# A change to a kernel

A Trainium2 kernel in raw Bass. Each change is traced through the code before it is run; then its result is given, and at the end why.

## The inputs

From the reference program:

~~~python
D_MODEL = 1024
BATCH = 1
SEQ = 256
DEPTH = 2
GRID_W = 64
CTX_LEN = 256
D_FF = ((8 * D_MODEL // 3 + 255) // 256) * 256
HALF_STEP = 0.5
N_MOD = 9
RMS_EPS = 1e-6
NEG_INF = -1e30
CONV_CH = D_MODEL // 4
CONV_K = 3
POOL_CH = D_MODEL // 4
POOL_WINDOWS = (2, 4, 8, 16)
POOL_GROUP = POOL_CH // 4
NA_HEAD_DIM = 64
NA_CH = D_MODEL // 2
NA_HEADS = NA_CH // NA_HEAD_DIM
NA_KH_MAX = 8
NA_KW = 16
NA_QC = 16
NA_KB = NA_QC + NA_KW - 1
D_MIX = CONV_CH + POOL_CH + NA_CH
OFF_B = CONV_CH
OFF_C = 2 * CONV_CH
OFF_P = 3 * CONV_CH
OFF_Q = 3 * CONV_CH + POOL_CH
OFF_K = OFF_Q + NA_CH
OFF_V = OFF_K + NA_CH
D_IN = OFF_V + NA_CH
DEPTH_2 = 1
D_MIX_2 = D_MODEL
RET_HEADS = 4
RET_DK = 128
RET_DV = 128
RET_CHUNK = 128
NSA_HEADS = 8
NSA_KV_GROUPS = 2
NSA_HPG = NSA_HEADS // NSA_KV_GROUPS
NSA_DH = 64
CMP_LEN = 32
CMP_STRIDE = 16
CMP_HID = 256
SEL_BLOCK = 64
SEL_TOPN = 16
WINDOW = 512
Q_BLOCK = 128
FORCED_SCORE = 1e9
ROPE_THETA = 10000.0
PEER_HEADS = 8
PEER_NKEYS = 128
def setup_inputs(seed=0):
    out = dict(first_inputs(seed))
    for name, value in second_inputs(seed + 1).items():
        if name != "x":
            out[name + "_2"] = value
    return out
def setup_inputs(seed=0):
    import zlib
    import numpy as np
    out = dict(_drawn_inputs(seed))
    spreads = {}
    factors = {'b_mod': 3.187,
     'norm_g': 4.059,
     'rpb': 8.0,
     'b_ada_2': 3.094,
     'g_norm_mix_2': 7.786,
     'pe_cmp_k_2': 8.0,
     'pe_cmp_v_2': 7.004,
     'w_cmp_k1_2': 3.443,
     'b_cmp_k1_2': 8.0,
     'w_cmp_k2_2': 3.182,
     'b_cmp_v1_2': 41.377,
     'g_norm_ffn_2': 6.626,
     'g_norm_final_2': 7.736}
    for name, (base, spread) in spreads.items():
        noise = np.random.default_rng([zlib.crc32(name.encode()), seed]).standard_normal(out[name].shape)
        drawn = base * np.exp(spread * noise) if base else spread * noise
        out[name] = __import__('jax').numpy.asarray(drawn.astype(out[name].dtype))
    for name, factor in factors.items():
        out[name] = (out[name] * factor).astype(out[name].dtype)
    return out
~~~

## The kernel

This version passes the check below. Parts that the changes do not touch are left out, as marked.

~~~python
from contextlib import ExitStack
import numpy as np
import concourse.bass as bass
from concourse import mybir
F32 = mybir.dt.float32
F32R = mybir.dt.float32r
U32 = mybir.dt.uint32
ALU = mybir.AluOpType
ACT = mybir.ActivationFunctionType
AX = mybir.AxisListType.X
P = 128
D = 1024
KT = D // P
S = 256
T2 = 2 * S
LAYERS = 2
D_FF = 2816
FT = D_FF // P
N_MOD = 9
LAYER_UNITS = N_MOD * KT // 2
ROWS = 32
MOD_UNITS = LAYERS * LAYER_UNITS + 6 * KT // 2
# ... lines 23 to 32 left out
CH_B, CH_C, CH_POOL, CH_Q, CH_K = 2, 4, 6, 8, 12
NA_H, DH = 8, 64
# ... lines 35 to 40 left out
NSA_H, NSA_G = 8, 2
CMP_LEN, CMP_STRIDE = 32, 16
NCB = (S - CMP_LEN) // CMP_STRIDE + 1
# ... lines 44 to 47 left out
    at = 0
# ... lines 49 to 58 left out
    at = 0
# ... lines 60 to 67 left out
        self.sem, self.base = sem, base
    def at(self, n):
        return n + self.base
class Signal:
    def __init__(self, ctx, nc, name):
        self.sem = ctx.enter_context(nc.semaphore(name))
        self.base = 0
    def at(self, n):
        return n + self.base
    def passed(self, n):
        self.base += n
    def take(self, n):
        span = Span(self.sem, self.base)
        self.base += n
        return span
class Stream:
# ... lines 84 to 94 left out
    def take(self, n):
        view = Units(self, self.g0)
        self.g0 += n
        return view
    def used_at(self, k):
        return 2 * k + 2 * (self.g0 + 1)
    def round(self, act, c, j, halves=(0, 1)):
        g = self.g0 + j
        for i in halves:
# ... lines 104 to 109 left out
            nc.scalar.activation(self.hi[:, g % 2, h], self.ring[:, g % NS, h], ACT.Copy).then_inc(self.rounded, 1)
# ... lines 111 to 131 left out
    def load(self, eng, lo, hi):
        hi = min(hi, self.total)
        first = 0
        for src, n in self.segments:
            a, b = max(lo, first), min(hi, first + n)
            if a < b:
# ... lines 138 to 144 left out
                for g in range(a + NS * cycles, b):
                    if g >= NS:
                        eng.wait_ge(self.split, 2 * (g - NS + 1))
                    eng.dma_start(self.ring[:, g % NS, :], src[g - first]).then_inc(self.loaded[g % NS], 16)
# ... lines 149 to 183 left out
class Chip:
    def __init__(self, ctx, nc, dram):
        def sb(name, shape, dt=F32):
            return ctx.enter_context(nc.sbuf_tensor(name, shape, dt))
        def sig(name):
            return Signal(ctx, nc, name)
        self.nc, self.dram, self.extra = nc, dram, {}
        self.bank = [ctx.enter_context(nc.psum_tensor(f"bank{b}", [P, 512], F32)) for b in range(8)]
# ... lines 192 to 204 left out
        self.squared, self.summed, self.rooted = sig("squared"), sig("summed"), sig("rooted")
        self.gathered, self.inverted, self.rstd_there = sig("gathered"), sig("inverted"), sig("rstd_there")
        self.silued, self.first_summed, self.y_there, self.ratio = sig("silued"), sig("first_summed"), sig("y_there"), sig("ratio")
        self.warm, self.norms = sb("warm", [P, 8]), 0
        self.evicted, self.biased, self.x2_there = sig("evicted"), sig("biased"), sig("x2_there")
        self.scaled, self.h_ready = sig("scaled"), sig("h_ready")
        self.dve_step, self.act_step, self.pool_step = sig("dve_step"), sig("act_step"), sig("pool_step")
        self.table, self.loaded_x, self.constants = sig("table"), sig("loaded_x"), sig("constants")
        self.product, self.copied, self.added = sig("product"), sig("copied"), sig("added")
        self.silu_done, self.gated = sig("silu_done"), sig("gated")
        self.mod_loaded = [sig("mod_loaded0"), sig("mod_loaded1")]
        self.hot0, self.hot1, self.spread, self.kept = sig("hot0"), sig("hot1"), sig("spread"), sig("kept")
        self.columns_there = sig("columns_there")
        self.mod_first = [sig(f"mod_first{n}") for n in range(4)]
        self.mod_step, self.mod_summed = sig("mod_step"), sig("mod_summed")
        self.mod_rounded, self.mod_split = sig("mod_rounded"), sig("mod_split")
        self.mod_moved, self.mod_turned = sig("mod_moved"), sig("mod_turned")
# ... lines 222 to 224 left out
        self.nmax, self.rsum = sb("nmax", [P, 4]), sb("rsum", [P, 4])
        self.gates = sb("gates", [P, 2, 24])
        self.nmax4, self.rsum4 = sb("nmax4", [P, 4, 2]), sb("rsum4", [P, 4, 2])
        self.iota = sb("iota", [P, P])
        self.split_in = sig("split_in")
        self.ffn_step = sig("ffn_step")
# ... lines 231 to 237 stand in the diff
    def col(self, name, at=0, n=None):
        lo, size = COLS[name]
        return self.cols[:, lo + at:lo + (size if n is None else at + n)]
    def take(self, ctx, width, words):
        sb = lambda name, shape, dt: ctx.enter_context(self.nc.sbuf_tensor(f"{name}_{width}", shape, dt))
        self.hi, self.lo = sb("operand_hi", [P, KT, width], F32R), sb("operand_lo", [P, KT, width], F32R)
        self.arena, self.words = sb("arena", [P, words], F32), words
    def take_more(self, ctx, name, words=0, **more):
        sb = lambda n, shape, dt: ctx.enter_context(self.nc.sbuf_tensor(f"{n}_{name}", shape, dt))
# ... lines 247 to 263 left out
A_Y = A_H
# ... lines 265 to 275 left out
A_FFN = A_GATE + 2 * T2 - A_WORDS
# ... lines 277 to 280 left out
class OldNorm:
    def __init__(self, chip, x, h, root, rstd, gain, shift, groups, width, split=True):
        self.chip, self.x, self.h, self.root, self.rstd = chip, x, h, root, rstd
        self.gain, self.shift, self.groups, self.t = gain, shift, groups, width
# ... lines 285 to 288 left out
    def scalar_root(self, act):
# ... lines 290 to 293 left out
        nc.scalar.activation(self.root[:, 0:t], c.bank[7][:, 0:t], ACT.Sqrt, bias=self.chip.eps[:, 0:1], scale=1.0 / D)\
            .then_inc(c.rooted.sem, 1)
    def scalar_scale(self, act):
        c, nc = self.chip, self.chip.nc
        for kt in range(KT):
            act.wait_ge(c.scaled.sem, c.scaled.at(kt + 1))
            for g, (lo, hi) in enumerate(self.groups):
                shift = 0.0 if self.shift is None else self.shift(kt, g)
                last = nc.scalar.activation(self.h[:, kt, lo:hi], self.h[:, kt, lo:hi], ACT.Identity,
                                            bias=shift, scale=self.gain(kt, g))
# ... lines 304 to 347 left out
class Norm:
    def __init__(self, chip, x, h, gain, shift, groups, after=None, first=0, spare=3, adds=KT - 2):
        self.chip, self.x, self.h, self.gain, self.shift = chip, x, h, gain, shift
        self.groups, self.width, self.after, self.first, self.spare = groups, groups[-1][1], after, first, spare
# ... lines 352 to 362 left out
        at = self.warm_at
# ... lines 364 to 369 left out
    def gather(self, dve, kt):
# ... lines 371 to 374 left out
        nc.vector.tensor_tensor(self.h[:, 0, 0:t], self.h[:, 0, 0:t], self.h[:, kt, 0:t], ALU.add).then_inc(self.gathered.sem, 1)
# ... lines 376 to 410 left out
    def scale(self, dve, kt, g):
# ... lines 412 to 440 left out
class DoubleNorm(Norm):
# ... lines 442 to 449 left out
    def sum(self, pe, kt):
        c, nc = self.chip, self.chip.nc
        pe.wait_ge(self.squared.sem, self.squared.at(kt + 1))
        for b in range(S // P):
            last = nc.tensor.matmul(c.bank[7][:, 2 * b:2 * b + 2], self.h[:, kt, b * P:(b + 1) * P], c.one_gain[:, kt, :],
                                    start=(kt == 0 and b == 0), stop=(kt == KT - 1 and b == S // P - 1))
        if kt == KT - 1:
            last.then_inc(self.summed.sem, 1)
# ... lines 458 to 490 left out
class Start:
    def __init__(self, chip, stream, norm):
        self.chip, self.norm = chip, norm
# ... lines 494 to 499 left out
        self.first_summed, self.copied, self.turned = chip.first_summed.take(self.n), chip.copied.take(self.n), chip.turned.take(self.n)
    def sync(self, sp):
        chip, d = self.chip, self.chip.dram
# ... lines 503 to 507 left out
        chip, nc, d = self.chip, self.chip.nc, self.chip.dram
# ... lines 509 to 522 left out
    def tensor(self, pe):
        chip, nc = self.chip, self.chip.nc
        def turn(l):
            pe.wait_ge(self.copied.sem, self.copied.at(l + 1))
# ... lines 527 to 529 left out
            last.then_inc(self.turned.sem, 1)
# ... lines 531 to 533 left out
        for l in range(self.n):
            pe.wait_ge(chip.mod_first[l % self.slots].sem, 16 * (l // self.slots + 1))
            if l >= 2:
                pe.wait_ge(self.copied.sem, self.copied.at(l - 1))
# ... lines 538 to 546 left out
    def scalar(self, act):
        chip, nc = self.chip, self.chip.nc
# ... lines 549 to 557 left out
        for l in range(self.n):
            act.wait_ge(self.first_summed.sem, self.first_summed.at(l + 1))
            if l >= 2:
                act.wait_ge(self.turned.sem, self.turned.at(l - 1))
            nc.scalar.activation(self.sums[0:2, l % 2, :], chip.bank[l % 2][0:2, 0:256], ACT.Copy)\
                .then_inc(self.copied.sem, 1)
        for j in range(2):
            self.units.round(act, 0, j)
    def vector(self, dve):
        chip, nc = self.chip, self.chip.nc
        dve.wait_ge(self.loaded_x.sem, self.loaded_x.at(16))
        self.norm.invert(dve)
        dve.wait_ge(self.turned.sem, self.turned.at(self.n))
        for b in range(2):
            dst = chip.mod_sums[:, 0:self.n, :].rearrange("p u (g b) -> p u g b", b=2)[:, :, :, b]
            src = chip.bank[2][:, 0:4 * self.n].rearrange("p (u b g) -> p u b g", b=2, g=2)[:, :, b, :]
# ... lines 574 to 578 left out
class Modulation:
    def __init__(self, chip, first, n, groups, early=0):
        self.chip, self.first, self.n, self.groups, self.early = chip, first, n // 2, groups, early
# ... lines 582 to 589 left out
        self.moved, self.turned = (s.take(1 + (early > 0)) for s in (chip.mod_moved, chip.mod_turned))
        self.rounded, self.halved, self.summed = (s.take(self.n) for s in (chip.mod_rounded, chip.mod_split, chip.mod_summed))
    def load(self, pool, i, j):
        for u in range(2):
            src = self.chip.dram["w_mods"][2 * (2 * i + j) + (self.first + u)].rearrange("p (k n) -> p k n", k=KT)
            pool.dma_start(self.w[:, j, u, :, :], src).then_inc(self.loaded[j].sem, 16)
# ... lines 596 to 598 left out
    def gpsimd(self, pool):
        c, nc = self.chip, self.chip.nc
        def take(i, j):
            d = 2 * i + j
            pool.wait_ge(self.rounded.sem, self.rounded.at(d + 1))
            if d:
                pool.wait_ge(self.summed.sem, self.summed.at(d))
            n = 512 * self.groups
            nc.gpsimd.tensor_tensor(self.lo[:, 0:n], self.flat(j), self.hi[:, 0:n].bitcast(F32), ALU.subtract)\
                .then_inc(self.halved.sem, 1)
# ... lines 609 to 618 left out
    def accumulate(self, dve, d, quarter):
# ... lines 620 to 625 left out
        for kt in (2 * quarter, 2 * quarter + 1):
            for g in range(self.groups):
                w = self.w[:, j, :, kt, :]
                acc = self.acc[:, j, g, :].rearrange("p (u n) -> p u n", u=2)
                scale = c.silu_c[:, kt, g:g + 1] if self.groups == 2 else c.silu_c2[:, kt:kt + 1]
# ... lines 631 to 636 left out
    def round(self, act, d):
# ... lines 638 to 641 left out
        nc.scalar.activation(self.hi[:, 0:512 * self.groups], self.flat(d % 2), ACT.Copy).then_inc(self.rounded.sem, 1)
    def sum(self, pe, d):
        c, nc = self.chip, self.chip.nc
        pe.wait_ge(self.halved.sem, self.halved.at(d + 1))
        for g in range(self.groups):
            row = self.groups * d + g
            pick = self.pick[:, ROWS - 1 - row:2 * ROWS - 1 - row]
            out = c.bank[6 + (d < self.early)][0:ROWS, :]
            final = d in (self.early - 1, self.n - 1) and g == self.groups - 1
            nc.tensor.matmul(out, pick, self.hi[:, g * 512:(g + 1) * 512], start=(d in (0, self.early) and g == 0), stop=False)
            last = nc.tensor.matmul(out, pick, self.lo[:, g * 512:(g + 1) * 512], start=False, stop=final)
        last.then_inc(self.summed.sem, 1)
    def move(self, act, upto):
        c, nc = self.chip, self.chip.nc
        act.wait_ge(self.summed.sem, self.summed.at(upto))
        nc.scalar.activation(self.rows[:, :], c.bank[6 + (upto == self.early)][0:ROWS, :], ACT.Copy).then_inc(self.moved.sem, 1)
    def turn(self, pe, upto):
        c, nc = self.chip, self.chip.nc
        pe.wait_ge(self.moved.sem, self.moved.at(1 if upto == self.early or not self.early else 2))
# ... lines 661 to 663 left out
        last.then_inc(self.turned.sem, 1)
    def collect(self, dve, lo, hi):
        c, nc = self.chip, self.chip.nc
        dve.wait_ge(self.turned.sem, self.turned.at(1 if hi == self.early or not self.early else 2))
        for g in range(self.groups):
            src = c.bank[6 + (hi == self.early)][:, 0:4 * ROWS].rearrange("p (u b d g) -> p g d u b", u=2, b=2, g=self.groups)
# ... lines 670 to 673 left out
def finish_mod(chip, dve, layer, lo, hi):
# ... lines 675 to 677 left out
    for b in range(2):
        src = chip.mod_sums[:, u0 + lo * KT // 2:u0 + hi * KT // 2, :].rearrange("p u (g b) -> p u g b", b=2)[:, :, :, b]
        bias = chip.col("b_mod", layer * N_MOD * KT + lo * KT + b, (hi - lo) * KT - b)[:, ::2]
# ... lines 681 to 692 left out
def finish_mod2(chip, dve):
    nc = chip.nc
    src = chip.mod_sums[:, LAYERS * LAYER_UNITS:MOD_UNITS, 0:2]
# ... lines 696 to 703 left out
def norm1(chip, layer, i, width, after=None, first=0, spare=3):
# ... lines 705 to 712 left out
    chip.take_more(ctx, name, A_FFN, hidden_hi=part, hidden_lo=part, mod_hi=mod, mod_lo=mod)
class Ffn:
    def __init__(self, chip, stream, layer, which, norm, work=None, finish=None, gate_first=False, mixed_in=None):
        self.chip, self.layer, self.which, self.norm, self.t = chip, layer, which, norm, norm.width
# ... lines 717 to 739 left out
        chip, units, work, t = self.chip, self.units, self.work, self.t
# ... lines 741 to 745 left out
        for n0, nh, u0, r0, d0, more in self.parts:
# ... lines 747 to 776 left out
        chip, nc, units, work, t = self.chip, self.chip.nc, self.units, self.work, self.t
# ... lines 778 to 780 left out
        for n0, nh, u0, r0, d0, more in self.parts:
# ... lines 782 to 810 left out
        chip, nc, units, work, t = self.chip, self.chip.nc, self.units, self.work, self.t
# ... lines 812 to 814 left out
        for n0, nh, u0, r0, d0, more in self.parts:
# ... lines 816 to 853 left out
class MixIn:
    def __init__(self, chip, stream, layer, last, norm, ffn):
        self.chip, self.layer, self.last, self.norm, self.ffn = chip, layer, last, norm, ffn
        self.hi, self.lo = chip.hi, chip.lo
        self.u, self.v = chip.part(A_U, 16, T2), chip.part(A_V, 4, 512)
        self.bias = chip.part(A_BIAS, NA_H * BIAS_ROWS * GRID)
        self.width = [S if last and n < CH_K else T2 for n in range(16)]
        self.units = stream.take(20)
        self.table, self.evicted, self.biased = chip.table.take(48), chip.evicted.take(20), chip.biased.take(1)
    def sync(self, sp):
        chip, d = self.chip, self.chip.dram
# ... lines 865 to 867 left out
        sp.dma_start(self.bias, d["rel_bias"][self.layer]).then_inc(self.table.sem, 16)
# ... lines 869 to 871 left out
    def gpsimd(self, pool):
        chip, nc = self.chip, self.chip.nc
        pool.wait_ge(self.table.sem, self.table.at(48))
        pool.wait_ge(self.evicted.sem, self.evicted.at(4))
        for half in range(2):
            b = self.bias[half * GRID:(half + 1) * GRID, :].rearrange("p (r k) -> p r k", k=GRID)
# ... lines 878 to 888 left out
    def tensor(self, pe):
        chip, nc, units, hi, lo = self.chip, self.chip.nc, self.units, self.hi, self.lo
        self.norm.sums(pe)
        self.norm.spread(pe)
        for n in range(0, 16):
            if n >= 4:
                pe.wait_ge(self.evicted.sem, self.evicted.at(n - 3))
            t = self.width[n]
# ... lines 897 to 899 left out
            elif n > 1:
# ... lines 901 to 906 left out
                    mm = product(nc, chip.bank[4 + tt][:, :], [((hi[:, kt, q], lo[:, kt, q]), w)],
                                 start=(kt == 0), stop=(kt == KT - 1))
                mm.then_inc(units.used, 1)
    def scalar(self, act):
        chip, nc, units = self.chip, self.chip.nc, self.units
        self.norm.root(act)
        self.norm.round(act)
# ... lines 914 to 920 stand in the diff
            units.round(act, 0, 18 + n)
        act.wait_ge(units.used, units.used_at(19))
        for tt in range(4):
            nc.scalar.activation(self.v[:, tt, :], chip.bank[4 + tt][:, :], ACT.Copy).then_inc(self.evicted.sem, 1)
    def vector(self, dve):
        self.norm.invert(dve)
        self.norm.operands(dve)
        for n in range(20):
            self.units.subtract(dve, 0, n + 2)
class Mix:
    def __init__(self, chip, layer, last, mix_in):
        self.chip, self.layer, self.mix_in = chip, layer, mix_in
        self.u, self.v, self.y = chip.part(A_U, 16, T2), chip.part(A_V, 4, 512), chip.part(A_Y, KT, T2)
        self.bias = chip.part(A_BIAS, NA_H, BIAS_ROWS * GRID)
        self.sc, self.pt = chip.part(A_SC, 4, 512), chip.part(A_PT, 8, 4 * P)
        self.ng = ng = 1 if last else 2
        self.t = ng * S
        self.z = chip.part(A_POOL, ng, S + 2)
        self.acc, self.tmp = chip.part(A_POOL + 544, ng, S), chip.part(A_POOL + 1088, ng, S)
        self.wide = S + 16
# ... lines 941 to 948 stand in the diff
        return (0, T2) if g == 0 else (S, T2)
    def score_bank(self, w):
        return (0, 1, 6, 7)[w % 4]
    def turned_probs(self, n, j, kt):
        return self.pt[:, 4 * (n % 2) + kt, :].rearrange("p (j q) -> p j q", j=2)[:, j, :]
    def sync(self, sp):
        pass
    def gpsimd(self, pool):
        chip, nc, layer, u, y, ng, t = self.chip, self.chip.nc, self.layer, self.u, self.y, self.ng, self.t
# ... lines 958 to 963 left out
        for b in range(2):
# ... lines 965 to 968 left out
            for k in (1, 2):
                step(eng.tensor_scalar(tmp, z[:, :, k:k + S], w(k), None, ALU.mult))
                step(eng.tensor_tensor(acc, acc, tmp, ALU.add))
            step(eng.tensor_tensor(y[:, b, 0:t].rearrange("p (g s) -> p g s", s=S), acc, uu(CH_B), ALU.mult))
        wide, a, c = self.wide, self.a, self.c
        for b in range(2):
# ... lines 975 to 978 left out
            src, dst = a, c
            for n in range(2 + 2 * b):
                gap, at = 1 << n, (2 << n) - 1
                step(eng.tensor_tensor(dst[:, :, at:wide], src[:, :, at:wide], src[:, :, at - gap:wide - gap], ALU.add))
                src, dst = dst, src
                if n >= 2 * b:
                    half, lo = n - 2 * b, 8 + gap - 1
                    q = slice(64 * half, 64 * half + 64)
                    inv = chip.extra["pool_inv"][q, b, :].unsqueeze(1).to_broadcast([64, ng, S])
                    step(eng.tensor_tensor(out[q, :, :], src[q, :, lo:lo + S], inv, ALU.mult))
            step(eng.tensor_tensor(out, out, vv, ALU.subtract))
        eng.sem_inc(self.mixed.sem, 1)
    def tensor(self, pe):
        chip, nc, items, keys = self.chip, self.chip.nc, self.items, self.keys
# ... lines 993 to 1000 stand in the diff
                po, q0 = 64 * (h % 2), g * S + qt * P
                nc.tensor.matmul(chip.bank[self.score_bank(w)][:, 0:hi - lo], u[po:po + 64, CH_Q + h // 2, q0:q0 + P],
                                 u[po:po + 64, CH_K + h // 2, lo:hi], start=True, stop=True)\
                    .then_inc(self.scored.sem, 1)
        def transposes(w):
            g, h, qt = items[w]
            pe.wait_ge(self.probs.sem, self.probs.at(w + 1))
            if w >= 2:
                pe.wait_ge(self.copied.sem, self.copied.at(w - 1))
            for kt in range((keys(g)[1] - keys(g)[0]) // P):
                mm = nc.tensor.transpose(chip.bank[2 + w % 2][:, kt * P:(kt + 1) * P],
                                         sc[:, w % 4, kt * P:(kt + 1) * P], chip.ident[:, :])
            mm.then_inc(self.turned.sem, 1)
        def values(n, part):
            g, _, _ = items[4 * n]
# ... lines 1016 to 1018 left out
            if part == 0:
                pe.wait_ge(self.copied.sem, self.copied.at(4 * n + 4))
                if n >= 2:
                    pe.wait_ge(self.moved.sem, self.moved.at(n - 1))
            for j in range(2):
                h = items[4 * n + j][1]
                mm = nc.tensor.matmul(chip.bank[4 + n % 2][64 * j:64 * j + 64, 0:S],
                                      v[:, part + 4 - nkt, h * DH:(h + 1) * DH], self.turned_probs(n, j, part),
                                      start=(part == 0), stop=(part == nkt - 1))
            if part == nkt - 1:
                mm.then_inc(self.product.sem, 1)
        pe.wait_ge(evicted.sem, evicted.at(16))
        scores(0)
# ... lines 1032 to 1040 stand in the diff
            values(len(items) // 4 - 1, part)
        pe.wait_ge(self.mixed.sem, self.mixed.at(1))
        for b in range(2):
            mm = nc.tensor.matmul(chip.bank[6 + b][:, 0:t], chip.extra["pool_w"][:, b, :], y[:, 2 + b, 0:t],
                                  start=True, stop=True)
        mm.then_inc(self.product.sem, 1)
    def scalar(self, act):
        chip, nc, items, keys = self.chip, self.chip.nc, self.items, self.keys
        y, sc, pt, t = self.y, self.sc, self.pt, self.t
# ... lines 1050 to 1058 stand in the diff
            n = w // 4
            act.wait_ge(self.turned.sem, self.turned.at(w + 1))
            if n >= 2:
                act.wait_ge(self.product.sem, self.product.at(n - 1))
            at = S * (w % 2) + P * qt
            nc.scalar.activation(pt[:, 4 * (n % 2):4 * (n % 2) + nkt, at:at + P],
                                 chip.bank[2 + w % 2][:, 0:nkt * P].rearrange("p (k q) -> p k q", q=P), ACT.Copy)\
                .then_inc(self.copied.sem, 1)
        def move(n):
            g, h, _ = items[4 * n]
# ... lines 1069 to 1080 stand in the diff
        move(len(items) // 4 - 1)
        act.wait_ge(self.product.sem, self.product.at(len(items) // 4 + 1))
        for b in range(2):
            nc.scalar.activation(y[:, 2 + b, 0:t], chip.bank[6 + b][:, 0:t], ACT.Copy,
                                 scale=chip.col("pool_scale", self.layer * 2 + b, 1)).then_inc(self.y_there.sem, 1)
    def vector(self, dve):
        chip, nc, items, keys = self.chip, self.chip.nc, self.items, self.keys
        sc, bias = self.sc, self.bias
        def scale(w):
            g, h, qt = items[w]
# ... lines 1091 to 1108 stand in the diff
            n = keys(g)[1] - keys(g)[0]
            dve.wait_ge(self.exped.sem, self.exped.at(w + 1))
            r = chip.rsum[:, w % 4:w % 4 + 1]
            in_order(dve, chip.dve_step, nc.vector.reciprocal(r, r))
            nc.vector.tensor_scalar(sc[:, w % 4, 0:n], sc[:, w % 4, 0:n], r, None, ALU.mult).then_inc(self.probs.sem, 1)
        dve.wait_ge(self.mix_in.biased.sem, self.mix_in.biased.at(1))
        scale(0)
        scale(1)
        for w in range(len(items)):
            if w + 2 < len(items):
                scale(w + 2)
            normalise(w)
class AddProduct:
    def __init__(self, chip, stream, x, y, gate, groups, mix=None):
        self.chip, self.x, self.y, self.gate, self.groups, self.mix = chip, x, y, gate, groups, mix
        self.hi, self.lo, self.t = chip.hi, chip.lo, groups[-1][1]
        self.units = stream.take(KT)
        self.copied, self.split_in, self.added = chip.copied.take(KT), chip.split_in.take(KT), chip.added.take(KT)
# ... lines 1127 to 1132 left out
        chip, units, t = self.chip, self.units, self.t
# ... lines 1134 to 1139 left out
    def scalar(self, act):
# ... lines 1141 to 1143 left out
        for kt in range(KT):
            nc.scalar.activation(self.hi[:, kt, 0:t], self.y[:, kt, 0:t], ACT.Copy).then_inc(self.copied.sem, 1)
# ... lines 1146 to 1151 left out
    def vector(self, dve):
        chip, nc, units, t = self.chip, self.chip.nc, self.units, self.t
        for kt in range(KT):
            dve.wait_ge(self.copied.sem, self.copied.at(kt + 1))
            nc.vector.tensor_tensor(self.lo[:, kt, 0:t], self.y[:, kt, 0:t], self.hi[:, kt, 0:t].bitcast(F32), ALU.subtract)\
                .then_inc(self.split_in.sem, 1)
        for n in range(KT):
# ... lines 1159 to 1162 left out
            for g, (lo, hi) in enumerate(self.groups):
                last = nc.vector.scalar_tensor_tensor(self.x[:, n, lo:hi], chip.bank[n % 4][:, lo:hi], self.gate(n, g),
                                                      self.x[:, n, lo:hi], ALU.mult, ALU.add)
# ... lines 1166 to 1170 left out
B_Y = B_VS + 512
# ... lines 1172 to 1178 left out
B_SC, B_PTS, B_PTC = B_HID + 128, B_HID + 128 + 2048, B_HID + 128 + 2048 + 1536
B_C = B_PTC + 2048
# ... lines 1181 to 1189 left out
class Proj:
    def __init__(self, chip, stream, norm):
        self.chip, self.norm = chip, norm
# ... lines 1193 to 1212 left out
        chip, nc, units, hi, lo = self.chip, self.chip.nc, self.units, self.hi, self.lo
# ... lines 1214 to 1222 left out
        for i, width in enumerate((512, 2 * P + 24)):
# ... lines 1224 to 1232 left out
    def scalar(self, act):
        chip, nc, units, u = self.chip, self.chip.nc, self.units, self.u
        self.norm.root(act)
        self.norm.round(act)
        for k in range(N_PROJ // 2):
# ... lines 1238 to 1240 left out
            if k == 0:
                nc.scalar.activation(u[:, 0, :], chip.bank[0][:, 0:S], ACT.Copy)
                nc.scalar.activation(u[:, 1, :], chip.bank[6][:, 0:S], ACT.Copy).then_inc(self.evicted.sem, 1)
# ... lines 1244 to 1263 left out
    at, n = TAB[name]
    return chip.part(B_TAB + at, *(shape or (n,)))
def stage_rope(chip):
    nc, u = chip.nc, chip.part(B_U, N_PROJ, S)
    pairs = [(n, min(n + 2, ROPE_ALL)) for n in range(0, ROPE_ALL, 2)]
    with nc.Block() as block:
        @block.tensor
        def _(pe):
            for k, (lo, hi) in enumerate(pairs):
# ... lines 1273 to 1275 left out
                mm.then_inc(chip.turned.sem, 1)
        @block.vector
        def _(dve):
            for k, (lo, hi) in enumerate(pairs):
# ... lines 1280 to 1284 left out
                dve.wait_ge(chip.turned.sem, chip.turned.at(k + 1))
# ... lines 1286 to 1289 left out
def stage_retention(chip):
# ... lines 1291 to 1296 left out
    with nc.Block() as block:
        @block.tensor
        def _(pe):
            def scores(h):
                if h >= 2:
                    pe.wait_ge(chip.probs.sem, chip.probs.at(h - 1))
                q, k, b = u[:, R_Q + h, :], u[:, R_K + h, :], chip.bank[h % 2]
                nc.tensor.matmul(b[:, 0:S], k[:, 0:P], q, start=True, stop=True)
                nc.tensor.matmul(b[:, S:384], k[:, P:S], q[:, P:S], start=True, stop=True).then_inc(chip.scored.sem, 1)
            scores(0)
            for h in range(RET_H):
                if h + 1 < RET_H:
                    scores(h + 1)
                pe.wait_ge(chip.probs.sem, chip.probs.at(h + 1))
# ... lines 1311 to 1314 left out
            pe.wait_ge(chip.copied.sem, chip.copied.at(2))
# ... lines 1316 to 1323 left out
        def _(act):
            nc.scalar.activation(u[:, R_G:R_G + RET_H, :], u[:, R_G:R_G + RET_H, :], ACT.Silu).then_inc(chip.silu_done.sem, 1)
            for n, part in enumerate(halves):
                act.wait_ge(chip.product.sem, chip.product.at(2 * n + 2))
                nc.scalar.activation(ry[:, part], chip.bank[2 + n][:, :], ACT.Copy).then_inc(chip.copied.sem, 1)
# ... lines 1329 to 1335 left out
        def _(dve):
            for h in range(RET_H):
                dve.wait_ge(chip.scored.sem, chip.scored.at(h + 1))
# ... lines 1339 to 1342 left out
                nc.vector.tensor_tensor(sr[:, h % 2, S:384], b[:, S:384], decay[:, h, 0:P], ALU.mult).then_inc(chip.probs.sem, 1)
            dve.wait_ge(chip.copied.sem, chip.copied.at(2))
# ... lines 1345 to 1354 left out
    for sig, n in ((chip.scored, 4), (chip.probs, 4), (chip.product, 4), (chip.copied, 2), (chip.summed, 4),
                   (chip.squared, 1), (chip.rooted, 1), (chip.scaled, 1), (chip.silu_done, 1)):
        sig.passed(n)
def stage_compress(chip):
# ... lines 1359 to 1367 left out
    s_c, mask01, add = chip.part(B_C, 16, 16), table(chip, "cmp_mask", 2, 16), table(chip, "cmp_add", 2, 16)
    top, tot = chip.part(B_C + 256, 16), chip.part(B_C + 272, 16)
    kc, vc = chip.part(B_C + 288, 16), chip.part(B_C + 304, 2, 64)
    sc = s_c[:, :, 0:NCB]
    with nc.Block() as block:
        @block.vector
        def _(dve):
            for n, chunk in enumerate((N_KC, N_VC)):
                for g in range(2):
                    src = u[64 * g:64 * g + 64, chunk, :]
# ... lines 1378 to 1390 left out
            dve.wait_ge(chip.scored.sem, chip.scored.at(1))
# ... lines 1392 to 1399 left out
            nc.vector.tensor_tensor(sc, sc, top.unsqueeze(2).to_broadcast([P, 16, NCB]), ALU.subtract).then_inc(chip.maxed.sem, 1)
            dve.wait_ge(chip.exped.sem, chip.exped.at(1))
# ... lines 1402 to 1410 left out
            nc.vector.tensor_tensor(sc, sc, tot.unsqueeze(2).to_broadcast([P, 16, NCB]), ALU.mult).then_inc(chip.probs.sem, 1)
        @block.tensor
        def _(pe):
# ... lines 1414 to 1419 left out
            for n in range(2):
                pe.wait_ge(chip.moved.sem, chip.moved.at(n + 1))
# ... lines 1422 to 1424 left out
                mm.then_inc(chip.turned.sem, 1)
# ... lines 1426 to 1434 left out
            pe.wait_ge(chip.copied.sem, chip.copied.at(1))
# ... lines 1436 to 1440 left out
            mm.then_inc(chip.scored.sem, 1)
            pe.wait_ge(chip.probs.sem, chip.probs.at(1))
# ... lines 1443 to 1447 left out
            mm.then_inc(chip.turned.sem, 1)
        @block.scalar
        def _(act):
            for n in range(2):
                act.wait_ge(chip.product.sem, chip.product.at(n + 1))
                nc.scalar.activation(raw[n][0:2 * NCB, :], chip.bank[n][0:2 * NCB, 0:256], ACT.Copy).then_inc(chip.moved.sem, 1)
            for n in range(2):
                act.wait_ge(chip.turned.sem, chip.turned.at(n + 1))
                for m in range(2):
                    nc.scalar.activation(hid[n][:, m, :], chip.bank[2 + n][:, 32 * m:32 * m + 2 * NCB], ACT.Gelu_apprx_tanh,
                                         bias=chip.col(("b_cmp_k", "b_cmp_v")[n], m, 1)).then_inc(chip.silu_done.sem, 1)
            act.wait_ge(chip.product.sem, chip.product.at(3))
            nc.scalar.activation(kc[:, 0:NCB], chip.bank[4][:, 0:NCB], ACT.Copy)
            nc.scalar.activation(vc[0:NCB, :, :].rearrange("p a b -> p (a b)"), chip.bank[5][0:NCB, 0:P], ACT.Copy).then_inc(chip.copied.sem, 1)
            act.wait_ge(chip.maxed.sem, chip.maxed.at(1))
            nc.scalar.activation(sc, sc, ACT.Exp).then_inc(chip.exped.sem, 1)
            act.wait_ge(chip.turned.sem, chip.turned.at(3))
            for b in range(4):
                nc.scalar.activation(ptc[0:NCB, 2 * b:2 * b + 2, :].rearrange("p a b -> p (a b)"), chip.bank[b][0:NCB, :], ACT.Copy)
    for sig, n in ((chip.gated, 1), (chip.scored, 1), (chip.maxed, 1), (chip.exped, 1), (chip.probs, 1), (chip.product, 3),
                   (chip.silu_done, 4), (chip.copied, 1), (chip.turned, 3), (chip.moved, 2)):
        sig.passed(n)
def stage_sparse(chip):
    nc = chip.nc
    u, vs, y = chip.part(B_U, N_PROJ, S), chip.part(B_VS, 2, S), chip.part(B_Y, KT, S)
    sc, pts, ptc = chip.part(B_SC, 4, 2, S), chip.part(B_PTS, 2, 2, 384), chip.part(B_PTC, NSA_H, S)
    vc, causal = chip.part(B_C + 304, 2, 64), table(chip, "causal")
    items = [(hh, qt) for hh in range(NSA_H) for qt in range(2)]
    with nc.Block() as block:
        @block.tensor
        def _(pe):
            def scores(w):
                hh, qt = items[w]
                po, nk = 64 * (hh % 2), P * (qt + 1)
                if w >= 2:
                    pe.wait_ge(chip.scores_read.sem, chip.scores_read.at(w - 1))
# ... lines 1484 to 1486 left out
                mm.then_inc(chip.scored.sem, 1)
            def transposes(w):
                hh, qt = items[w]
                pe.wait_ge(chip.probs.sem, chip.probs.at(w + 1))
                if w >= 2:
                    pe.wait_ge(chip.copied.sem, chip.copied.at(w - 1))
                for br in range(2):
                    for kt in range(qt + 1):
                        mm = nc.tensor.transpose(chip.bank[2 + w % 2][:, (2 * br + kt) * P:(2 * br + kt + 1) * P],
                                                 sc[:, w % 4, br, kt * P:(kt + 1) * P], chip.ident[:, :])
                mm.then_inc(chip.turned.sem, 1)
            def values(hh):
                g = hh % 2
                pe.wait_ge(chip.copied.sem, chip.copied.at(2 * hh + 2))
                if hh >= 2:
                    pe.wait_ge(chip.moved.sem, chip.moved.at(hh - 1))
# ... lines 1503 to 1518 left out
        def _(act):
            def exps(w):
                hh, qt = items[w]
                nk = P * (qt + 1)
                act.wait_ge(chip.maxed.sem, chip.maxed.at(w + 1))
                for br in range(2):
                    last = nc.scalar.activation(sc[:, w % 4, br, 0:nk], sc[:, w % 4, br, 0:nk], ACT.Exp,
                                                bias=chip.nmax4[:, w % 4, br:br + 1], accum_out=chip.rsum4[:, w % 4, br:br + 1])
                last.then_inc(chip.exped.sem, 1)
            def copies(w):
                hh, qt = items[w]
                act.wait_ge(chip.turned.sem, chip.turned.at(w + 1))
                if hh >= 2:
                    act.wait_ge(chip.product.sem, chip.product.at(hh - 1))
                src = chip.bank[2 + w % 2][:, :].rearrange("p (b k) -> p b k", b=2)
                nc.scalar.activation(pts[:, hh % 2, :, P * qt:P * qt + P * (qt + 1)], src[:, :, 0:P * (qt + 1)], ACT.Copy)\
                    .then_inc(chip.copied.sem, 1)
            def move(hh):
                po = 64 * (hh % 2)
                act.wait_ge(chip.product.sem, chip.product.at(hh + 1))
                nc.scalar.activation(y[po:po + 64, 4 + hh // 2, :], chip.bank[4 + hh % 2][po:po + 64, 0:S], ACT.Copy)\
                    .then_inc(chip.moved.sem, 1)
# ... lines 1541 to 1550 left out
        def _(dve):
            def scale(w):
# ... lines 1553 to 1555 left out
                dve.wait_ge(chip.scored.sem, chip.scored.at(w + 1))
                if w >= 4:
                    dve.wait_ge(chip.turned.sem, chip.turned.at(w - 3))
                nc.vector.scalar_tensor_tensor(s, chip.bank[w % 2][:, :].rearrange("p (b k) -> p b k", b=2)[:, :, 0:nk], 0.125,
                                               causal[:, S - nk:S].unsqueeze(1).to_broadcast([P, 2, nk]), ALU.mult, ALU.add)\
                    .then_inc(chip.scores_read.sem, 1)
                dve.wait_ge(chip.scores_read.sem, chip.scores_read.at(w + 1))
                nc.vector.tensor_reduce(chip.nmax4[:, w % 4, :], s, AX.X, ALU.max, negate=True).then_inc(chip.maxed.sem, 1)
            def normalise(w):
# ... lines 1565 to 1567 left out
                dve.wait_ge(chip.exped.sem, chip.exped.at(w + 1))
                in_order(dve, chip.dve_step, nc.vector.reciprocal(r, r))
                in_order(dve, chip.dve_step, nc.vector.tensor_tensor(r, r, chip.gates[:, qt, 3 * hh + 1:3 * hh + 3], ALU.mult))
                nc.vector.tensor_tensor(s, s, r.unsqueeze(2).to_broadcast([P, 2, nk]), ALU.mult).then_inc(chip.probs.sem, 1)
# ... lines 1572 to 1578 left out
    for sig in (chip.scored, chip.scores_read, chip.maxed, chip.exped, chip.probs, chip.turned, chip.copied):
# ... lines 1580 to 1582 left out
class Scores:
    def __init__(self, chip, stream, norm):
        self.chip, self.norm = chip, norm
# ... lines 1586 to 1589 left out
        self.table, self.evicted, self.scored = chip.table.take(16), chip.evicted.take(8), chip.scored.take(1)
# ... lines 1591 to 1595 left out
    def tensor(self, pe):
        chip, nc, units, q, keys = self.chip, self.chip.nc, self.units, self.q, self.keys
# ... lines 1598 to 1612 left out
        mm.then_inc(self.scored.sem, 1)
    def scalar(self, act):
        chip, nc, units, q = self.chip, self.chip.nc, self.units, self.q
        self.norm.root(act)
        self.norm.round(act)
        for k in range(8):
# ... lines 1619 to 1621 left out
            if k == 0:
                nc.scalar.activation(q[:, 0, :], chip.bank[0][:, 0:S], ACT.Copy)
                nc.scalar.activation(q[:, 1, :], chip.bank[6][:, 0:S], ACT.Copy).then_inc(self.evicted.sem, 1)
# ... lines 1625 to 1628 left out
        act.wait_ge(self.scored.sem, self.scored.at(1))
# ... lines 1630 to 1645 left out
def stage_retrieve(chip):
# ... lines 1647 to 1664 left out
    with nc.Block() as block:
        @block.gpsimd
        def _(pool):
# ... lines 1668 to 1677 left out
        def _(dve):
# ... lines 1679 to 1689 left out
            def best(values, index, source, spare, lo=0, hi=0):
                both = list(zip(values, index, source, spare))
                at = [lo + (hi - lo) * n // 4 for n in range(5)]
                for half in range(2):
                    k = slice(8 * half, 8 * half + 8)
                    src = [x[3] if half else x[2] for x in both]
# ... lines 1696 to 1709 left out
            for tt in range(2):
# ... lines 1711 to 1744 left out
                nc.vector.tensor_tensor(w, t3, t3[:, :, 0:1].to_broadcast([P, PH, TOPK]), ALU.subtract)\
                    .then_inc(chip.maxed.sem, 1)
                dve.wait_ge(chip.exped.sem, chip.exped.at(tt + 1))
                step(nc.vector.tensor_reduce(total, w, AX.X, ALU.add))
                step(nc.vector.reciprocal(total, total))
                nc.vector.tensor_tensor(w, w, total.unsqueeze(2).to_broadcast([P, PH, TOPK]), ALU.mult)\
                    .then_inc(chip.probs.sem, 1)
# ... lines 1752 to 1754 left out
        def _(act):
            def keep(c, j):
                if j % 2:
                    act.wait_ge(chip.spread.sem, chip.spread.at(HOTS * c + (j + 1)))
                    nc.scalar.activation(weight[:, bass.ds(HOTS * c + (j - 1), 2), :].rearrange("p a b -> p (a b)"),
                                         chip.bank[4 + j // 2][:, 0:2 * P], ACT.Copy).then_inc(chip.kept.sem, 1)
            for tt in range(2):
                act.wait_ge(chip.maxed.sem, chip.maxed.at(tt + 1))
                nc.scalar.activation(slots[:, 2, :], slots[:, 2, :], ACT.Exp).then_inc(chip.exped.sem, 1)
                act.wait_ge(chip.turned.sem, chip.turned.at(tt + 1))
# ... lines 1765 to 1769 left out
        def _(pe):
# ... lines 1771 to 1780 left out
            for tt in range(2):
                pe.wait_ge(chip.probs.sem, chip.probs.at(tt + 1))
                for n in range(3):
                    mm = nc.tensor.transpose(chip.bank[tt][:, n * P:(n + 1) * P], slots[:, n, :], chip.ident[:, :])
                mm.then_inc(chip.turned.sem, 1)
                over_tokens(pe, tt, lambda c, j: spread(c, j, tt))
    for sig in (chip.maxed, chip.exped, chip.probs, chip.turned, chip.columns_there):
        sig.passed(2)
    for sig in (chip.hot0, chip.spread):
# ... lines 1790 to 1793 left out
def stage_experts(chip, stream):
# ... lines 1795 to 1798 left out
    with nc.Block() as block:
        @block.sync
        def _(sp):
            stream.load_ahead(sp, 2 * steps)
        @block.tensor
        def _(pe):
# ... lines 1805 to 1830 left out
        def _(act):
# ... lines 1832 to 1843 left out
        def _(dve):
# ... lines 1845 to 1866 left out
def stage_finish(chip, out):
# ... lines 1868 to 1871 left out
    with nc.Block() as block:
        @block.scalar
        def _(act):
            for n in range(4):
                nc.scalar.activation(o[:, n // 2, (n % 2) * 512:(n % 2 + 1) * 512], chip.bank[4 + n][:, :], ACT.Copy)\
                    .then_inc(chip.copied.sem, 1)
        @block.tensor
        def _(pe):
            pe.wait_ge(chip.copied.sem, chip.copied.at(4))
            for kt in range(KT):
# ... lines 1882 to 1884 left out
                mm.then_inc(chip.turned.sem, 1)
        @block.vector
        def _(dve):
            for kt in range(KT):
                dve.wait_ge(chip.turned.sem, chip.turned.at(2 * (kt // 2) + 2))
# ... lines 1890 to 1893 left out
    with nc.Block() as block:
# ... lines 1895 to 1898 left out
        def _(sp):
# ... lines 1900 to 1902 left out
def run(nc, stages):
    with nc.Block() as block:
        @block.sync
        def _(sp):
# ... lines 1907 to 1909 left out
        def _(pool):
# ... lines 1911 to 1913 left out
        def _(pe):
# ... lines 1915 to 1917 left out
        def _(act):
# ... lines 1919 to 1921 left out
        def _(dve):
            for stage in stages:
                stage.vector(dve)
def build(nc, dram, out):
    with ExitStack() as ctx:
        chip = Chip(ctx, nc, dram)
# ... lines 1928 to 1933 left out
        with ExitStack() as first:
# ... lines 1935 to 1938 left out
            for l in range(LAYERS):
                last = l == LAYERS - 1
                width = S if last else T2
# ... lines 1942 to 1954 left out
                with ExitStack() as sublayer:
# ... lines 1956 to 1959 left out
                    add = AddProduct(chip, stream, x, chip.part(A_Y, KT, T2),
# ... lines 1961 to 1970 left out
        with ExitStack() as second:
# ... lines 1972 to 1979 left out
            add = AddProduct(chip, stream, chip.x2, chip.part(B_Y, KT, S),
# ... lines 1981 to 2088 left out
def kernel(**inputs):
# ... lines 2090 to 2093 left out
    dram = {k: nc.dram_tensor(f"in_{k}", v.shape, mybir.dt.from_np(v.dtype), kind="ExternalInput").ap()
# ... lines 2095 to 2099 left out
~~~

## The check

Each version is built for the chip and then run in the instruction-level simulator with its race detector on. The run must end, and the outputs must be finite and agree with the reference within bounds. A version can fail by a data race, a semaphore race, a deadlock, NaN or inf, wrong values, a read of memory that it has not written, or a refusal by the build. The simulator fills memory that was never written with NaN and refuses most reads of bytes that still belong to an earlier tile.

## Change 1, to the kernel above

~~~diff
--- before.py
+++ after.py
@@ -231,7 +231,7 @@
         self.gelu_done = sig("gelu_done")
         self.scored, self.scores_read, self.maxed = sig("scored"), sig("scores_read"), sig("maxed")
         self.exped, self.probs, self.turned = sig("exped"), sig("probs"), sig("turned")
-        self.moved, self.mixed = sig("moved"), sig("mixed")
+        self.moved, self.mixed, self.carried = sig("moved"), sig("mixed"), sig("carried")
     def keep_warm(self, pe, bank, n):
         for _ in range(n):
             self.nc.tensor.matmul(self.bank[bank][:, 0:P], self.ones[:, :], self.ident[:, :], start=True, stop=True)
@@ -914,7 +914,8 @@
         for n in range(16):
             units.round(act, 0, n + 2, [0])
             act.wait_ge(units.used, units.used_at(n))
-            nc.scalar.activation(self.u[:, n, 0:self.width[n]], chip.bank[n % 4][:, 0:self.width[n]], ACT.Copy)\
+            nc.scalar.activation(self.u[:, n, 0:self.width[n]], chip.bank[n % 4][:, 0:self.width[n]], ACT.Copy,
+                                 scale=DH ** -0.5 if CH_Q <= n < CH_K else 1.0)\
                 .then_inc(self.evicted.sem, 1)
             units.round(act, 0, n + 2, [1])
         for n in range(4):
@@ -941,8 +942,10 @@
         self.a, self.c = chip.part(A_POOL, ng, self.wide), chip.part(A_POOL + 544, ng, self.wide)
         self.items = [(g, 2 * hp + j, qt) for g in range(ng) for hp in range(NA_H // 2) for qt in range(2) for j in range(2)]
         n = len(self.items)
-        self.scored, self.scores_read, self.maxed, self.exped, self.probs, self.turned, self.copied = (
-            s.take(n) for s in (chip.scored, chip.scores_read, chip.maxed, chip.exped, chip.probs, chip.turned, chip.copied))
+        self.local = sum(g == 0 for g, _, _ in self.items)
+        self.scores_read, self.carried = chip.scores_read.take(self.local), chip.carried.take(self.local)
+        self.scored, self.maxed, self.exped, self.probs, self.turned, self.copied = (
+            s.take(n) for s in (chip.scored, chip.maxed, chip.exped, chip.probs, chip.turned, chip.copied))
         self.product, self.moved, self.mixed = chip.product.take(n // 4 + 1), chip.moved.take(n // 4), chip.mixed.take(1)
         self.y_there = chip.y_there.take(2)
     def keys(self, g):
@@ -993,8 +996,11 @@
         u, v, y, sc, pt, t = self.u, self.v, self.y, self.sc, self.pt, self.t
         evicted = self.mix_in.evicted
         def scores(n):
-            if n >= 2:
+            if n >= 2 and 2 * n - 3 < self.local:
                 pe.wait_ge(self.scores_read.sem, self.scores_read.at(2 * n - 2))
+                pe.wait_ge(self.carried.sem, self.carried.at(2 * n - 2))
+            elif n >= 2:
+                pe.wait_ge(self.exped.sem, self.exped.at(2 * n - 2))
             for w in (2 * n, 2 * n + 1):
                 g, h, qt = items[w]
                 lo, hi = keys(g)
@@ -1032,9 +1038,9 @@
         pe.wait_ge(evicted.sem, evicted.at(20))
         scores(1)
         for w in range(len(items)):
+            transposes(w)
             if w % 2 == 0 and w // 2 + 2 < len(items) // 2:
                 scores(w // 2 + 2)
-            transposes(w)
             if w >= 4:
                 values(w // 4 - 1, w % 4)
         for part in range(4):
@@ -1050,9 +1056,20 @@
         def exps(w):
             g, h, qt = items[w]
             n = keys(g)[1] - keys(g)[0]
+            src = sc[:, w % 4, 0:n] if g == 0 else chip.bank[self.score_bank(w)][:, 0:n]
             act.wait_ge(self.maxed.sem, self.maxed.at(w + 1))
-            nc.scalar.activation(sc[:, w % 4, 0:n], sc[:, w % 4, 0:n], ACT.Exp, bias=chip.nmax[:, w % 4:w % 4 + 1],
+            if g and w >= 4:
+                act.wait_ge(self.turned.sem, self.turned.at(w - 3))
+            nc.scalar.activation(sc[:, w % 4, 0:n], src, ACT.Exp, bias=chip.nmax[:, w % 4:w % 4 + 1],
                                  accum_out=chip.rsum[:, w % 4:w % 4 + 1]).then_inc(self.exped.sem, 1)
+        def carry(w):
+            if w >= self.local:
+                return
+            act.wait_ge(self.scored.sem, self.scored.at(w + 1))
+            if w >= 4:
+                act.wait_ge(self.turned.sem, self.turned.at(w - 3))
+            nc.scalar.activation(sc[:, w % 4, S:T2], chip.bank[self.score_bank(w)][:, S:T2], ACT.Copy)\
+                .then_inc(self.carried.sem, 1)
         def copies(w):
             g, h, qt = items[w]
             nkt = (keys(g)[1] - keys(g)[0]) // P
@@ -1069,12 +1086,16 @@
             act.wait_ge(self.product.sem, self.product.at(n + 1))
             nc.scalar.activation(y[:, 4 + h // 2, g * S:(g + 1) * S], chip.bank[4 + n % 2][:, 0:S],
                                  ACT.Copy).then_inc(self.moved.sem, 1)
+        for w in range(3):
+            carry(w)
         exps(0)
         exps(1)
         for w in range(len(items)):
             if w + 2 < len(items):
                 exps(w + 2)
             copies(w)
+            if w + 3 < len(items):
+                carry(w + 3)
             if w >= 8 and w % 4 == 1:
                 move(w // 4 - 2)
         move(len(items) // 4 - 2)
@@ -1091,18 +1112,15 @@
             n = keys(g)[1] - keys(g)[0]
             s, bank = sc[:, w % 4, :], chip.bank[self.score_bank(w)]
             dve.wait_ge(self.scored.sem, self.scored.at(w + 1))
-            if w >= 4:
-                dve.wait_ge(self.turned.sem, self.turned.at(w - 3))
             if g == 0:
+                if w >= 4:
+                    dve.wait_ge(self.turned.sem, self.turned.at(w - 3))
                 r0 = (2 - 2 * qt) * GRID
-                nc.vector.scalar_tensor_tensor(s[:, 0:S], bank[:, 0:S], 0.125, bias[:, h, r0:r0 + S], ALU.mult, ALU.add)
-                nc.vector.tensor_scalar(s[:, S:T2], bank[:, S:T2], 0.125, None, ALU.mult)\
+                nc.vector.tensor_tensor(s[:, 0:S], bank[:, 0:S], bias[:, h, r0:r0 + S], ALU.add)\
                     .then_inc(self.scores_read.sem, 1)
-            else:
-                nc.vector.tensor_scalar(s[:, 0:n], bank[:, 0:n], 0.125, None, ALU.mult)\
-                    .then_inc(self.scores_read.sem, 1)
-            dve.wait_ge(self.scores_read.sem, self.scores_read.at(w + 1))
-            nc.vector.tensor_reduce(chip.nmax[:, w % 4:w % 4 + 1], s[:, 0:n], AX.X, ALU.max, negate=True)\
+                dve.wait_ge(self.scores_read.sem, self.scores_read.at(w + 1))
+                dve.wait_ge(self.carried.sem, self.carried.at(w + 1))
+            nc.vector.tensor_reduce(chip.nmax[:, w % 4:w % 4 + 1], s if g == 0 else bank[:, 0:n], AX.X, ALU.max, negate=True)\
                 .then_inc(self.maxed.sem, 1)
         def normalise(w):
             g, h, qt = items[w]
~~~

### Trace

1. Hunks in order.
 - `Chip`: new `carried` semaphore.
 - `MixIn.scalar`: evictions of chunks 8 to 11 get `scale=DH ** -0.5`.
 - `Mix.__init__`: `scores_read` and `carried` take `self.local`; the other five signals take n.
 - `scores`: waits on `scores_read` and `carried`, or on `exped`, before rewriting score banks 0, 1, 6, 7.
 - PE loop: `transposes(w)` now precedes `scores(w // 2 + 2)`.
 - ACT: `exps` reads PSUM for g=1. New `carry` copies `bank[:, S:T2]` to `sc[:, w % 4, S:T2]`.
 - DVE `scale`: 0.125 is gone. For g=0 a `tensor_tensor` adds the bias on columns 0:256. For g=1 the reduce reads the bank directly.

2. Counts. With ng=2 there are 2·4·2·2 = 32 items, 16 of them with g=0, so `local` is 16. With ng=1, both are 16. DVE increments `scores_read` once per g=0 item and `carry` increments `carried` once per g=0 item, 16 each. The early `return` in `carry` for w≥16 keeps that count. Both spans start at their signals' bases, and later users begin after the shortened take. One more semaphore is added to those printed.

3. Is the scaling the same? DH is 64, so the factor is 0.125, an exact power of two. It applies to n = 8..11, which are exactly the chunks read as `CH_Q + h // 2`. The products therefore arrive already scaled, and bias is added after scaling as before. For g=0, `s` is 512 wide and n = 512. For g=1, n = 256 and the matmul wrote `[0:hi - lo]` = 0:256. Values and shapes agree. `tensor_tensor` has one PSUM input and one SBUF input, and the ScalarE read of PSUM is legal.

4. Does PE overwrite a score bank too early? `scores(2)` writes banks 0 and 1 for items 4 and 5 and waits for `scores_read.at(2)` and `carried.at(2)`, so both readers of items 0 and 1 are done. `scores(9)` tests 15 < 16 and waits for 16 on both. `scores(10)` takes the other branch and waits `exped.at(18)`, covering items 16 and 17. Those exponentials waited on `maxed`, so the DVE reduces are covered too. `scores(15)` waits `exped.at(28)`. The final pool products use banks 6 and 7 after every `probs` wait. Reuse is closed.

5. Can the new order deadlock? PE issues `scores(0)` and `scores(1)`, so `carry(0..2)` can see `scored` 1 to 3. DVE runs `scale(0)`, `scale(1)`, `scale(2)`, `normalise(0)`. ACT runs `exps(0)`, `exps(1)`, `exps(2)`, `copies(0)`. `normalise(0)` gives `probs` 1, then `transposes(0)` gives `turned` 1, so `copies(0)` and `carry(3)` proceed. Only then does `scale(3)` need `carried` 4, and it stands after `normalise(0)`. PE then issues `scores(2)`, which `carry(4)` needs at ACT trip 1; its waits, 2 and 2, are already met.

6. Middle trip, odd w=7: `carry(10)` needs `scored` 11 from `scores(5)`, issued in PE trip 6 after `transposes(6)`. That waits for 8 on both signals, met by `carry(7)` and `scale(7)`. Transition: `exps(16)` at ACT trip 14 needs `scale(16)`, with scores from PE trip 12. `scores(10)` at PE trip 16 needs `exps(17)` from ACT trip 15, which needs nothing after it. The last tails keep `move` and `values` in the old order. No cycle appears.

7. Is a `sc` slot rewritten early? `carry(4)` waits `turned.at(1)`, so the old transpose of slot 0 is done. DVE keeps that wait for g=0. For g=1, DVE no longer writes scores into `sc`, and `exps` takes over `turned.at(w - 3)`. At w=16 it waits for 13, which covers item 12 in slot 0. That also covers DVE's last use of `rsum` slot 0 through `probs`.

8. Are `nmax` and the reads of `sc` ordered? `scale(w)` follows `normalise(w - 3)`, which waited for `exped.at(w - 2)`, so the old `nmax` reader, w-4, has finished. The g=0 reduce waits for both halves, `scores_read.at(w + 1)` and `carried.at(w + 1)`. `exps` waits on `maxed`, so ScalarE's own carried half is complete as well.

9. Who reads a g=0 score bank, and when? ACT: `act.wait_ge(self.scored.sem, self.scored.at(w + 1))`, then `bank[:, S:T2]`. DVE: `dve.wait_ge(self.scored.sem, self.scored.at(w + 1))`, then `bank[:, 0:S]`. For w=1 both use all partitions of bank 1. DVE's wait for `carried.at(2)` stands after its read, and ACT has no wait on `scores_read`. Does another line order them? Before `scale(1)`, DVE has waited only for `carried.at(1)`; ACT goes from `carry(0)` directly to `carry(1)`. Nothing orders the two reads.

10. Does a later trip close it? For w=4, ACT has `scored` 5 and `turned` 1; DVE has the same two waits. `carry(4)` follows `copies(1)`, and `scale(4)` follows `normalise(1)`. `copies(1)` requires `turned` 2, hence `probs` 2, but DVE can start the read of item 4 right after issuing `normalise(1)`, while ACT starts `carry(4)` after the copy. Either side may come first, and overlap is possible.

11. Are disjoint columns and pure reads safe? The Trainium skill, on PSUM bank collisions, counts a ScalarE read against a VectorE read in one bank and quadrant, disjoint columns included, as a collision, with wrong data for the readers. Columns 0:256 and 256:512 are one 2 KiB bank. The old code gave both halves to DVE; the change splits them over two engines. In g=1 the second reader waits on `maxed`, so only g=0 is exposed.

12. Weighing. Bank reuse, slot reuse, counts, scaling and progress all close. The remaining fault is the unordered ScalarE and VectorE access to each g=0 score bank, first possible at items 0 and 1. The read-against-read form is uncertain if the check compares only bytes with a write. The forecast is a PSUM bank conflict, with sizeable room for a pass.

Verdict before the run: it fails with a data race (chance of passing: 50 in 100).

### Result

The version failed with a data race.

~~~text
PsumBankConflict: PSUM bank conflict (core 0): Activation READ(bank0) and the earlier DVE READ(bank0) both use PSUM bank 0, partitions 0-31, and nothing orders them: the earlier instruction is DVE instruction #640 and engine Activation is only synchronized with DVE instructions through #635.
Prior Instruction I-15535 : DVE TensorTensor wait:S[scored]>=1 out=[dt.float32@extension_mixer0_set+13312:[[21504, 128], [1, 256]]] in=[dt.float32@bank0_set:[[512, 128], [1, 256]], dt.float32@extension_mixer0_set+10368:[[21504, 128], [1, 256]]] op=AluOpType.add  update:S[scores_read]++1
Current Instruction I-12065 : ACT Activation wait:S[scored]>=1 out=[dt.float32@extension_mixer0_set+13568:[[21504, 128], [1, 256]]] in=[dt.float32@bank0_set+256:[[512, 128], [1, 256]], 0, 1, 0] func=ActivationFunctionType.Copy  update:S[carried]++1
~~~

## Trying a fix

Step 9 found this fault. The message's ACT Copy reads `bank0_set+256` after `scored`>=1; the earlier DVE add, #640, reads bank 0, while Activation knows DVE only through #635. Moving DVE's existing `carried` wait before its read orders every g=0 pair.

~~~diff
--- before.py
+++ after.py
@@ -1116,9 +1116,9 @@
                 if w >= 4:
                     dve.wait_ge(self.turned.sem, self.turned.at(w - 3))
+                dve.wait_ge(self.carried.sem, self.carried.at(w + 1))
                 r0 = (2 - 2 * qt) * GRID
                 nc.vector.tensor_tensor(s[:, 0:S], bank[:, 0:S], bias[:, h, r0:r0 + S], ALU.add)\
                     .then_inc(self.scores_read.sem, 1)
                 dve.wait_ge(self.scores_read.sem, self.scores_read.at(w + 1))
-                dve.wait_ge(self.carried.sem, self.carried.at(w + 1))
             nc.vector.tensor_reduce(chip.nmax[:, w % 4:w % 4 + 1], s if g == 0 else bank[:, 0:n], AX.X, ALU.max, negate=True)\
                 .then_inc(self.maxed.sem, 1)
~~~

DVE now starts its g=0 bank read only after `carry(w)` has finished its own. `carry(w)` needs `scored` and an older `turned`, never `scores_read` of item w, so the moved wait adds no cycle, and the counts stay 16. The g=1 reads are already ordered by `maxed`. What remains is the early ACT write to `sc`, no longer behind `biased`, into an arena whose offsets are left out. A pass is likely. Chance of passing: 86 in 100.

The patched version passed the check.

The patched version passed, so the run bears out the moved wait; it was not run on a chip. The patch cures the fault, since ScalarE's read of an item ends before VectorE's begins. It gives up the overlap of those two reads and nothing else of the change. A wait in `carry` for `scores_read.at(w + 1)` would order them the other way. The run met no fault from the early `sc` write that the forecast feared.

## Why change 1 failed

The rule is from the message and from the Trainium skill's page on PSUM: ScalarE and VectorE must not use one bank and quadrant at once, two reads of disjoint columns included. Before the change both halves were read on VectorE, in one queue. On trn2 that page gives wrong data and status 1004 when such reads overlap, so a chip would be exposed; it was not run there.

The trace in hindsight. The forecast was right. Step 9 decided it, and step 11 supplied the rule.

One count in step 1 is false: it says that the other five signals take n, but the new line gives n to six, `scored`, `maxed`, `exped`, `probs`, `turned` and `copied`. Nothing later rests on it. The counts that the verdict weighs hold on a recount: 16 local items of 32 with two groups, `scores_read` and `carried` at 16 each, `scores(10)` waiting for `exped.at(18)`, `exps(16)` waiting for `turned.at(13)`.

The result settles the doubt in step 12: the check does flag two reads with no write. The named pair is item 0, which step 12 listed with item 1. The patched version's pass supports the closures on slots, scaling and progress in the simulator. The verdict used no left-out line.

To carry over. When a change splits the accesses to one quadrant of a PSUM bank between ScalarE and VectorE, check that semaphore waits order one access before the other, even if the columns are disjoint and neither engine writes. A wait placed after the second read protects only what follows it.
